# MoE tail reworked: the overflow path for experts with more than 128 tokens runs after the final norm and adds into the token-major PSUM accumulators

A Trainium2 kernel in Tile, reviewed for correctness before it was run.

## The reference

~~~python
import math
import jax
import jax.numpy as jnp
from jax import lax
import numpy as np
D_MODEL = 1024
BATCH = 1
SEQ = 256
DEPTH = 2
MEM_LEN = 256
D_RG = 1024
RG_BLOCKS = 4
RG_BLOCK = D_RG // RG_BLOCKS
RG_C = 8.0
CONV_W = 4
D_ML = 1024
ML_HEADS = 4
ML_HEAD_DIM = D_ML // ML_HEADS
ML_CHUNK = 128
D_XA = 1024
XA_HEADS = 4
XA_HEAD_DIM = D_XA // XA_HEADS
N_BRANCH = 3
N_IN = 2 * D_RG + 2 * D_ML + 2 * ML_HEADS + D_XA + N_BRANCH * D_MODEL
D_FF = 3584
N_EXPERTS = 8
TOP_K = 2
MOE_BLOCK = 128
N_DENSE = (DEPTH + 1) // 2
N_MOE = DEPTH // 2
EPS = 1e-6
kernel_name = "hybrid_rglru_mlstm_memxattn_moe"
def rms_norm(x, g):
    xf = x.astype(jnp.float32)
    y = xf * lax.rsqrt(jnp.mean(xf * xf, axis=-1, keepdims=True) + EPS)
    return (y * g.astype(jnp.float32)).astype(x.dtype)
def causal_dwconv(x, w, b):
    C = x.shape[-1]
    y = lax.conv_general_dilated(
        x, w[:, None, :].astype(x.dtype), window_strides=(1,),
        padding=[(w.shape[0] - 1, 0)], dimension_numbers=("NWC", "WIO", "NWC"),
        feature_group_count=C)
    return y + b
def block_diag(x, w):
    G, bi, bo = w.shape
    xs = x.reshape(*x.shape[:-1], G, bi)
    return jnp.einsum("...gi,gio->...go", xs, w).reshape(*x.shape[:-1], G * bo)
def split_columns(z):
    sizes = [D_RG, D_RG, D_ML, D_ML, ML_HEADS, ML_HEADS, D_XA, N_BRANCH * D_MODEL]
    out = []
    off = 0
    for s in sizes:
        out.append(z[..., off:off + s])
        off += s
    return out
def rg_lru(x, w_a, b_a, w_x, b_x, lam):
    xf = x.astype(jnp.float32)
    r = jax.nn.sigmoid(block_diag(x, w_a).astype(jnp.float32) + b_a.astype(jnp.float32))
    i = jax.nn.sigmoid(block_diag(x, w_x).astype(jnp.float32) + b_x.astype(jnp.float32))
    log_a = -RG_C * r * jax.nn.softplus(-lam.astype(jnp.float32))
    a = jnp.exp(log_a)
    b_term = jnp.sqrt(-jnp.expm1(2.0 * log_a)) * (i * xf)
    def combine(left, right):
        a1, b1 = left
        a2, b2 = right
        return a1 * a2, a2 * b1 + b2
    _, h = lax.associative_scan(combine, (a, b_term), axis=1)
    return h.astype(x.dtype)
def mlstm_chunkwise(q, k, v, i_pre, f_pre):
    B, S, H, d = q.shape
    L = ML_CHUNK
    NC = S // L
    def to_chunks(t):
        t = t.reshape(B, NC, L, H, *t.shape[3:])
        return jnp.moveaxis(t, (1, 3), (0, 2))
    qc, kc, vc = to_chunks(q), to_chunks(k), to_chunks(v)
    ic = to_chunks(i_pre)
    lfc = to_chunks(jax.nn.log_sigmoid(f_pre))
    causal = jnp.tril(jnp.ones((L, L), dtype=bool))
    def step(carry, inp):
        C, n, m = carry
        qb, kb, vb, ib, lf = inp
        b = jnp.cumsum(lf, axis=-1)
        g = b + m[..., None]
        D = b[..., :, None] - b[..., None, :] + ib[..., None, :]
        D = jnp.where(causal, D, -jnp.inf)
        m_row = jnp.maximum(g, jnp.max(D, axis=-1))
        W = jnp.exp(D - m_row[..., None]) * jnp.einsum("bhjd,bhsd->bhjs", qb, kb)
        inter = jnp.exp(g - m_row)
        num = inter[..., None] * jnp.einsum("bhjk,bhkv->bhjv", qb, C) + jnp.einsum("bhjs,bhsv->bhjv", W, vb)
        den = inter * jnp.einsum("bhjk,bhk->bhj", qb, n) + jnp.sum(W, axis=-1)
        h = num / jnp.maximum(jnp.abs(den), jnp.exp(-m_row))[..., None]
        bL = b[..., -1]
        dL = bL[..., None] - b + ib
        m_new = jnp.maximum(bL + m, jnp.max(dL, axis=-1))
        decay = jnp.exp(bL + m - m_new)
        wL = jnp.exp(dL - m_new[..., None])
        C_new = decay[..., None, None] * C + jnp.einsum("bhs,bhsk,bhsv->bhkv", wL, kb, vb)
        n_new = decay[..., None] * n + jnp.einsum("bhs,bhsk->bhk", wL, kb)
        return (C_new, n_new, m_new), h
    init = (jnp.zeros((B, H, d, d), jnp.float32), jnp.zeros((B, H, d), jnp.float32),
            jnp.zeros((B, H), jnp.float32))
    _, hc = lax.scan(step, init, (qc, kc, vc, ic, lfc))
    return jnp.moveaxis(hc, (0, 2), (1, 3)).reshape(B, S, H, d)
def mlstm_branch(u, o_pre, i_pre, f_pre, conv_w, conv_b, w_q, w_k, w_v, b_i, b_f, norm_g):
    B, S, _ = u.shape
    c = jax.nn.silu(causal_dwconv(u, conv_w, conv_b))
    q = block_diag(c, w_q).reshape(B, S, ML_HEADS, ML_HEAD_DIM).astype(jnp.float32)
    k = block_diag(c, w_k).reshape(B, S, ML_HEADS, ML_HEAD_DIM).astype(jnp.float32) * (ML_HEAD_DIM ** -0.5)
    v = block_diag(u, w_v).reshape(B, S, ML_HEADS, ML_HEAD_DIM).astype(jnp.float32)
    ig = i_pre.astype(jnp.float32) + b_i.astype(jnp.float32)
    fg = f_pre.astype(jnp.float32) + b_f.astype(jnp.float32)
    h = mlstm_chunkwise(q, k, v, ig, fg)
    o = jax.nn.sigmoid(o_pre.astype(jnp.float32)).reshape(B, S, ML_HEADS, ML_HEAD_DIM)
    h = o * h
    h = h * lax.rsqrt(jnp.mean(h * h, axis=-1, keepdims=True) + EPS)
    return (h.reshape(B, S, D_ML) * norm_g.astype(jnp.float32)).astype(u.dtype)
def memory_attention(q, mem_n, w_kv):
    B, S, _ = q.shape
    M = mem_n.shape[1]
    kv = (mem_n @ w_kv).reshape(B, M, 2, XA_HEADS, XA_HEAD_DIM)
    k, v = kv[:, :, 0], kv[:, :, 1]
    qh = q.reshape(B, S, XA_HEADS, XA_HEAD_DIM)
    s = jnp.einsum("bshd,bmhd->bhsm", qh, k).astype(jnp.float32) * (XA_HEAD_DIM ** -0.5)
    p = jax.nn.softmax(s, axis=-1).astype(q.dtype)
    o = jnp.einsum("bhsm,bmhd->bshd", p, v)
    return o.reshape(B, S, D_XA)
def swiglu(x, w1, w3, w2):
    return (jax.nn.silu(x @ w1) * (x @ w3)) @ w2
def moe_swiglu(x2, router_w, router_b, w1, w3, w2):
    T, D = x2.shape
    logits = (x2 @ router_w).astype(jnp.float32) + router_b.astype(jnp.float32)
    top_val, top_idx = lax.top_k(logits, TOP_K)
    gates = jax.nn.softmax(top_val, axis=-1).astype(x2.dtype)
    A = T * TOP_K
    e_flat = top_idx.reshape(A).astype(jnp.int32)
    g_flat = gates.reshape(A)
    tok_flat = jnp.arange(A, dtype=jnp.int32) // TOP_K
    order = jnp.argsort(e_flat)
    e_sorted = e_flat[order]
    tok_sorted = tok_flat[order]
    g_sorted = g_flat[order]
    counts = jnp.bincount(e_flat, length=N_EXPERTS).astype(jnp.int32)
    padded = ((counts + MOE_BLOCK - 1) // MOE_BLOCK) * MOE_BLOCK
    start = jnp.cumsum(counts) - counts
    pend = jnp.cumsum(padded)
    pstart = pend - padded
    dest = pstart[e_sorted] + (jnp.arange(A, dtype=jnp.int32) - start[e_sorted])
    P = A + N_EXPERTS * MOE_BLOCK
    NB = P // MOE_BLOCK
    buf_tok = jnp.zeros((P,), jnp.int32).at[dest].set(tok_sorted)
    buf_g = jnp.zeros((P,), x2.dtype).at[dest].set(g_sorted)
    blk_start = jnp.arange(NB, dtype=jnp.int32) * MOE_BLOCK
    blk_e = jnp.minimum(jnp.searchsorted(pend, blk_start, side="right"), N_EXPERTS - 1).astype(jnp.int32)
    def expert_block(args):
        tok_b, e_b = args
        xb = x2[tok_b]
        return swiglu(xb, w1[e_b], w3[e_b], w2[e_b])
    y_blk = lax.map(expert_block, (buf_tok.reshape(NB, MOE_BLOCK), blk_e))
    y = y_blk.reshape(P, D) * buf_g[:, None]
    return jnp.zeros((T, D), x2.dtype).at[buf_tok].add(y)
def setup_inputs(seed: int = 0) -> dict:
    key = jax.random.key(seed)
    ks = iter(jax.random.split(key, 48))
    f32 = jnp.float32
    def nrm(shape, scale):
        return jax.random.normal(next(ks), shape, f32) * scale
    def gain(shape):
        return 1.0 + nrm(shape, 0.05)
    res_scale = (2.0 * DEPTH) ** -0.5
    u = jax.random.uniform(next(ks), (DEPTH, D_RG), f32, minval=0.9, maxval=0.999)
    p = u ** (1.0 / RG_C)
    rg_lambda = jnp.log(p) - jnp.log1p(-p)
    ml_b_f = jnp.linspace(3.0, 6.0, ML_HEADS, dtype=f32)[None, :] + nrm((DEPTH, ML_HEADS), 0.1)
    return {
        "x": nrm((BATCH, SEQ, D_MODEL), 1.0),
        "mem": nrm((BATCH, MEM_LEN, D_MODEL), 1.0),
        "norm_mix_g": gain((DEPTH, D_MODEL)),
        "w_in": nrm((DEPTH, D_MODEL, N_IN), D_MODEL ** -0.5),
        "conv_rg_w": nrm((DEPTH, CONV_W, D_RG), CONV_W ** -0.5),
        "conv_rg_b": nrm((DEPTH, D_RG), 0.02),
        "rg_w_a": nrm((DEPTH, RG_BLOCKS, RG_BLOCK, RG_BLOCK), RG_BLOCK ** -0.5),
        "rg_b_a": nrm((DEPTH, D_RG), 0.1),
        "rg_w_x": nrm((DEPTH, RG_BLOCKS, RG_BLOCK, RG_BLOCK), RG_BLOCK ** -0.5),
        "rg_b_x": nrm((DEPTH, D_RG), 0.1),
        "rg_lambda": rg_lambda,
        "conv_ml_w": nrm((DEPTH, CONV_W, D_ML), CONV_W ** -0.5),
        "conv_ml_b": nrm((DEPTH, D_ML), 0.02),
        "ml_w_q": nrm((DEPTH, ML_HEADS, ML_HEAD_DIM, ML_HEAD_DIM), ML_HEAD_DIM ** -0.5),
        "ml_w_k": nrm((DEPTH, ML_HEADS, ML_HEAD_DIM, ML_HEAD_DIM), ML_HEAD_DIM ** -0.5),
        "ml_w_v": nrm((DEPTH, ML_HEADS, ML_HEAD_DIM, ML_HEAD_DIM), ML_HEAD_DIM ** -0.5),
        "ml_b_i": nrm((DEPTH, ML_HEADS), 0.1),
        "ml_b_f": ml_b_f,
        "ml_norm_g": gain((DEPTH, D_ML)),
        "mem_norm_g": gain((DEPTH, D_MODEL)),
        "w_kv": nrm((DEPTH, D_MODEL, 2 * D_XA), D_MODEL ** -0.5),
        "w_br_rg": nrm((DEPTH, D_RG, D_MODEL), D_RG ** -0.5),
        "w_br_ml": nrm((DEPTH, D_ML, D_MODEL), D_ML ** -0.5),
        "w_br_xa": nrm((DEPTH, D_XA, D_MODEL), D_XA ** -0.5),
        "b_merge": nrm((DEPTH, N_BRANCH * D_MODEL), 0.1),
        "w_out": nrm((DEPTH, D_MODEL, D_MODEL), D_MODEL ** -0.5 * res_scale),
        "norm_ffn_g": gain((DEPTH, D_MODEL)),
        "ffn_w1": nrm((N_DENSE, D_MODEL, D_FF), D_MODEL ** -0.5),
        "ffn_w3": nrm((N_DENSE, D_MODEL, D_FF), D_MODEL ** -0.5),
        "ffn_w2": nrm((N_DENSE, D_FF, D_MODEL), D_FF ** -0.5 * res_scale),
        "router_w": nrm((N_MOE, D_MODEL, N_EXPERTS), D_MODEL ** -0.5),
        "router_b": nrm((N_MOE, N_EXPERTS), 0.01),
        "moe_w1": nrm((N_MOE, N_EXPERTS, D_MODEL, D_FF), D_MODEL ** -0.5),
        "moe_w3": nrm((N_MOE, N_EXPERTS, D_MODEL, D_FF), D_MODEL ** -0.5),
        "moe_w2": nrm((N_MOE, N_EXPERTS, D_FF, D_MODEL), D_FF ** -0.5 * res_scale),
        "final_norm_g": gain((D_MODEL,)),
    }
def reference(x, mem, norm_mix_g, w_in, conv_rg_w, conv_rg_b, rg_w_a, rg_b_a, rg_w_x, rg_b_x,
              rg_lambda, conv_ml_w, conv_ml_b, ml_w_q, ml_w_k, ml_w_v, ml_b_i, ml_b_f, ml_norm_g,
              mem_norm_g, w_kv, w_br_rg, w_br_ml, w_br_xa, b_merge, w_out, norm_ffn_g,
              ffn_w1, ffn_w3, ffn_w2, router_w, router_b, moe_w1, moe_w3, moe_w2, final_norm_g):
    B, S, D = x.shape
    for l in range(DEPTH):
        h = rms_norm(x, norm_mix_g[l])
        z = h @ w_in[l]
        a_x, a_y, m_u, m_o, m_i, m_f, xa_q, gate_pre = split_columns(z)
        xa_c = causal_dwconv(a_x, conv_rg_w[l], conv_rg_b[l])
        y_rg = rg_lru(xa_c, rg_w_a[l], rg_b_a[l], rg_w_x[l], rg_b_x[l], rg_lambda[l]) * jax.nn.gelu(a_y)
        y_ml = mlstm_branch(m_u, m_o, m_i, m_f, conv_ml_w[l], conv_ml_b[l], ml_w_q[l], ml_w_k[l],
                            ml_w_v[l], ml_b_i[l], ml_b_f[l], ml_norm_g[l])
        mem_n = rms_norm(mem, mem_norm_g[l])
        y_xa = memory_attention(xa_q, mem_n, w_kv[l])
        gates = jax.nn.sigmoid((gate_pre + b_merge[l]).astype(jnp.float32)).astype(x.dtype)
        gates = gates.reshape(B, S, N_BRANCH, D)
        merged = (gates[:, :, 0] * (y_rg @ w_br_rg[l])
                  + gates[:, :, 1] * (y_ml @ w_br_ml[l])
                  + gates[:, :, 2] * (y_xa @ w_br_xa[l]))
        x = x + merged @ w_out[l]
        h2 = rms_norm(x, norm_ffn_g[l])
        j = l // 2
        if l % 2 == 0:
            f = swiglu(h2, ffn_w1[j], ffn_w3[j], ffn_w2[j])
        else:
            f = moe_swiglu(h2.reshape(B * S, D), router_w[j], router_b[j],
                           moe_w1[j], moe_w3[j], moe_w2[j]).reshape(B, S, D)
        x = x + f
    return rms_norm(x, final_norm_g)
_drawn_inputs = setup_inputs
def setup_inputs(seed=0):
    import zlib
    import numpy as np
    out = dict(_drawn_inputs(seed))
    spreads = {}
    factors = {'rg_b_a': 25.764,
     'rg_b_x': 14.311,
     'ml_b_i': 200.0,
     'mem_norm_g': 7.505,
     'router_b': 13.319,
     'conv_rg_b': 3.409,
     'conv_ml_b': 4.557,
     'ml_norm_g': 3.371}
    for name, (base, spread) in spreads.items():
        noise = np.random.default_rng([zlib.crc32(name.encode()), seed]).standard_normal(out[name].shape)
        drawn = base * np.exp(spread * noise) if base else spread * noise
        out[name] = jnp.asarray(drawn.astype(out[name].dtype))
    for name, factor in factors.items():
        out[name] = (out[name] * factor).astype(out[name].dtype)
    return out
~~~

## The kernel before

This version deadlocked:

~~~text
DeadlockException: Deadlock detected!
Tile u3320_19051 (needed by I-19032, BassTileConditionalBlock from kernel.py::840) is waiting for a slot of tag 'u' of pool 'up' (bufs=10); only 4 of that tag's slots are held (by Xh2975_17596, Xl2976_17597, hth1480_11417, htl1481_11418), but this control-flow block can't start until as many are free as its body uses.
If the tiles on a line above must be live at the same time, raise bufs= for their tag or give some of them another tag.
  line 983, in kernel: with tile.TileContext(nc) as tc:
~~~

Parts that the change does not touch are left out, as marked.

~~~python
from contextlib import ExitStack
import concourse.bass as bass
import concourse.tile as tile
from concourse import mybir
from concourse._compat import with_exitstack
F32 = mybir.dt.float32
F32R = mybir.dt.float32r
I32 = mybir.dt.int32
U32 = mybir.dt.uint32
AF = mybir.ActivationFunctionType
OP = mybir.AluOpType
AX = mybir.AxisListType
P = 128
T = 256
D = 1024
KB = D // P
L = 2
H = 4
HD = 256
FF = 3584
NF = FF // 512
NE = 8
EPS = 1e-6
BIG = 1.0e4
RAWS = 6
PARTS = 5
PAD = 128
WS_AT = (16, 48)
WM_AT = (0, 0)
EVERY = 3
AHEAD = ((1, 0, 0), (3, 0, 0), (1, 0, 1), (3, 0, 1), (2, 0, 0))
PER = 160
(V_NORM, V_RGW, V_RGB, V_BA, V_BX, V_LAM, V_MLW, V_MLB, V_MLG, V_MEMG, V_BM, V_FFN) = (
    0, 8, 40, 48, 56, 64, 72, 104, 112, 120, 128, 152)
V_FIN = L * PER
V_BI = V_FIN + 8
V_RB = V_BI + 8 * L
NV = V_RB + NE
C_ID, C_TS, C_TI, C_MB, C_IO = 0, 128, 256, 384, 512
NC_ = C_IO + T
S_Q, S_U, S_AX, S_AY, S_G, S_K, S_BR, S_OUT = 0, 2, 4, 6, 8, 14, 16, 22
@with_exitstack
def trunk(ctx, tc, xT, memT, vecs, consts, lin, linm, gif, bdw, rtw, f1, f3, f2, e1, e3, e2, fing, out):
    nc = tc.nc
    cp = ctx.enter_context(tc.tile_pool(name="cp", bufs=1))
    up = ctx.enter_context(tc.tile_pool(name="up", bufs=10))
    wp = ctx.enter_context(tc.tile_pool(name="wp", bufs=2))
    gp = ctx.enter_context(tc.tile_pool(name="gp", bufs=2))
    sp = ctx.enter_context(tc.tile_pool(name="sp", bufs=2))
    pp = ctx.enter_context(tc.tile_pool(name="pp", bufs=4, space=bass.MemoryType.PSUM))
# ... lines 51 to 66 left out
    def unit(dt=F32, shape=(P, KB, T), name="u"):
        return up.tile(list(shape), dt, tag="u", name=nm(name))
    def bank(tag="mm"):
        return pp.tile([P, 512], F32, tag=tag, name=nm(tag))
    def small(shape, tag, dt=F32, bufs=2):
        return sp.tile(list(shape), dt, tag=tag, name=nm(tag), bufs=bufs)
    def scr(shape, dt=F32):
        return small(shape, "t2", dt, bufs=3)
    act = nc.scalar.activation
    dve = nc.vector
    stt = nc.vector.scalar_tensor_tensor
    vec = cp.tile([P, NV], F32, name="vec")
    con = cp.tile([P, NC_], F32, name="con")
    x = cp.tile([P, KB, T], F32, name="x")
    ident = con[:, C_ID:C_ID + P]
    ones = cp.tile([P, P], F32, name="ones")
    gfin = cp.tile([P, D], F32, name="gfin")
    def lcol(l, off, b):
        return vec[:, l * PER + off + b:l * PER + off + b + 1]
    def mm(o, lhsT, rhs, start, stop, **kw):
        nc.tensor.matmul(o, lhsT, rhs, start=start, stop=stop, **kw)
    def transpose(o, i):
        n = i.shape[0]
        nc.tensor.transpose(o, i, con[0:n, C_ID:C_ID + n])
    def passes(o, wh, wl, xh, xl, first, last, **kw):
        mm(o, wh, xh, first, False, **kw)
        mm(o, wh, xl, False, False, **kw)
# ... lines 94 to 97 left out
    def wload(src):
        halves = []
        for hf in range(2):
            raw = wp.tile(list(src.shape)[1:], F32, tag="raw", name=nm("raw"), bufs=RAWS)
# ... lines 102 to 104 left out
    def half(shape, tag, at):
        return view(wp.tile([P, 1024 + PAD], F32R, tag=tag, name=nm(tag), bufs=PARTS), shape, at)
# ... lines 107 to 111 left out
    def gated(shape):
        return [gp.tile(list(shape), F32R, tag=tag, name=nm(tag), bufs=2) for tag in ("gh_", "gl_")]
    def ws_half(raw, xh, xl, ps):
        for h in range(2):
            wh, wl = wsplit(raw[:, h * 4:(h + 1) * 4], WS_AT)
# ... lines 117 to 252 left out
    def bd_load(i, l):
        raw = wp.tile([P, 4, 2, 256], F32, tag="raw", name=nm("raw"), bufs=RAWS)
# ... lines 255 to 260 left out
    def bd_cm(w, g, s):
        ps = bank("ax")
        for j in range(2):
            c = slice(j * P, (j + 1) * P)
            for ib in range(2):
                passes(ps[:, j * T:(j + 1) * T], w[0][:, g, ib, c], w[1][:, g, ib, c], s[0][:, ib], s[1][:, ib],
                       ib == 0, ib == 1)
        return ps
    def bd_tm(ps, w, g, s, t, j):
        tk = slice(t * P, (t + 1) * P)
        for ib in range(2):
            passes(ps[:, j * 256:(j + 1) * 256], s[0][:, ib, tk], s[1][:, ib, tk], w[0][:, g, ib], w[1][:, g, ib],
                   ib == 0, ib == 1)
    def rg_a(l):
# ... lines 275 to 277 left out
        o = small((P, 8), "lmo")
        stt(n, lam, -1.0, lam, op0=OP.mult, op1=OP.max)
        act(t, n, AF.Exp, scale=-1.0)
        log1p(o, t, (P, 8), "lp")
        dve.tensor_scalar(n, lam, -1.0, 0.0, op0=OP.mult, op1=OP.max)
        dve.tensor_add(o, o, n)
        dve.tensor_scalar_mul(o, o, 8.0)
        return o
    def rglru(l, ax):
# ... lines 287 to 292 left out
        for gg in range(0, 4, 2):
            ws_ = [wsplit(w[:, gg:gg + 2], WS_AT) for w in raws]
            for g in range(2):
                b0 = 2 * (gg + g)
                s2 = pair(xc[:, b0:b0 + 2])
                for w, dst, bo in ((ws_[0], r, V_BA), (ws_[1], i, V_BX)):
                    ps = bd_cm(w, g, s2)
                    for j in range(2):
                        act(dst[:, b0 + j], ps[:, j * T:(j + 1) * T], AF.Sigmoid, bias=lcol(l, bo, b0 + j))
                dve.tensor_mul(i[:, b0:b0 + 2], i[:, b0:b0 + 2], xc[:, b0:b0 + 2])
        dve.tensor_tensor(r, r, sp8[:, :, None].to_broadcast([P, KB, T]), op=OP.mult)
        a = unit(name="a")
        act(a, r, AF.Exp, scale=-1.0)
        act(r, r, AF.Tanh)
        for hf in range(2):
            s = slice(hf * 4, hf * 4 + 4)
            dve.tensor_mul(xc[:, s], a[:, s], a[:, s])
            stt(r[:, s], xc[:, s], 1.0, r[:, s], op0=OP.add, op1=OP.mult)
            act(r[:, s], r[:, s], AF.Sqrt)
            dve.tensor_mul(i[:, s], r[:, s], i[:, s])
            for b in range(hf * 4, hf * 4 + 4):
                dve.tensor_tensor_scan(xc[:, b], a[:, b], i[:, b], 0.0, op0=OP.mult, op1=OP.add)
        return xc
    def rg_out(l, xc, ay, yh, yl):
        for s in (slice(0, 4), slice(4, 8)):
            dve.tensor_mul(xc[:, s], xc[:, s], ay[:, s])
            split(yh[:, s], yl[:, s], xc[:, s])
    def mlstm(l, u, zps, o, yh, yl):
# ... lines 321 to 329 left out
        ls = small((P, 2, H), "zl")
        stt(n, zf, -1.0, zf, op0=OP.mult, op1=OP.max)
        act(t, n, AF.Exp, scale=-1.0)
        log1p(ls, t, (P, 2, H), "lz")
        stt(ls, zf, 0.0, ls, op0=OP.min, op1=OP.subtract)
        pb = bank("ax")
        mm(pb[:, 0:8], con[:, C_TI:C_TI + P], ls.rearrange("p c h -> p (c h)"), True, True)
        bb = small((P, 2, H), "zb")
        dve.tensor_copy(bb, pb[:, 0:8].rearrange("p (c h) -> p c h", c=2))
# ... lines 339 to 346 left out
        M = small((4, 256), "zM", bufs=1)
        m1 = small((4, 2), "zm1", bufs=1)
        dve.tensor_tensor_scan(M[:, 0:128], aT[:, 0:128], aT[:, 0:128], 0.0, op0=OP.max, op1=OP.max)
        dve.tensor_add(m1[:, 0:1], aT[:, 383:384], M[:, 127:128])
        dve.tensor_scalar_mul(m1[:, 1:2], M[:, 127:128], -1.0)
        dve.tensor_tensor_scan(M[:, 128:256], aT[:, 128:256], aT[:, 128:256], m1[:, 0:1], op0=OP.max, op1=OP.max)
        rw = small((4, 256), "zrw", bufs=1)
        act(rw[:, 0:128], aT[:, 0:128], AF.Exp, bias=m1[:, 1:2])
        act(rw[:, 128:256], M[:, 128:256], AF.Exp, bias=m1[:, 0:1], scale=-1.0)
        pt = bank("ax")
        transpose(pt[:, 0:4], M[:, 0:128])
        transpose(pt[:, 4:8], M[:, 128:256])
        transpose(pt[:, 8:12], rw[:, 0:128])
        transpose(pt[:, 12:16], rw[:, 128:256])
        em = small((P, 2, H), "zem")
        dve.tensor_add(em, bb, pt[:, 0:8].rearrange("p (c h) -> p c h", c=2))
        act(em, em, AF.Exp, scale=-1.0)
        wi = small((P, 2, H), "zwi")
        dve.tensor_copy(wi, pt[:, 8:16].rearrange("p (c h) -> p c h", c=2))
        cv = unit(name="cv")
        conv(cv, u, l, V_MLW, V_MLB)
        for b in range(0, KB, 2):
            act(cv[:, b:b + 2], cv[:, b:b + 2], AF.Silu)
        qT = unit(name="qT")
        kT = unit(name="mkT")
        kt = unit(shape=(P, D), name="kt")
        raws = (bd_load(2, l), bd_load(3, l))
        for gg in range(0, 4, 2):
            wq, wk = [wsplit(w[:, gg:gg + 2], WS_AT) for w in raws]
            pk = bank("ax")
            for g in range(2):
                b0 = 2 * (gg + g)
                s2 = pair(cv[:, b0:b0 + 2])
                ps = bd_cm(wq, g, s2)
                act(qT[:, b0:b0 + 2], ps.rearrange("p (b t) -> p b t", b=2), AF.Copy)
                ps = bd_cm(wk, g, s2)
                act(kT[:, b0:b0 + 2], ps.rearrange("p (b t) -> p b t", b=2), AF.Copy, scale=1.0 / 16.0)
                bd_tm(pk, wk, g, s2, 0, g)
            act(kt[:, gg * 256:(gg + 2) * 256], pk, AF.Copy, scale=1.0 / 16.0)
        v = unit(shape=(P, 2, D), name="mv")
        raw = bd_load(4, l)
        for gg in range(0, 4, 2):
            wv = wsplit(raw[:, gg:gg + 2], WS_AT)
            pv = [bank("ax"), bank("ax")]
            for g in range(2):
                b0 = 2 * (gg + g)
                s2 = pair(u[:, b0:b0 + 2])
                for t in range(2):
                    bd_tm(pv[t], wv, g, s2, t, g)
            for t in range(2):
                act(v[:, t, gg * 256:(gg + 2) * 256], pv[t], AF.Copy)
# ... lines 398 to 400 left out
        for h in range(H):
            dve.tensor_scalar_mul(kt[:, h * 256:(h + 1) * 256], kt[:, h * 256:(h + 1) * 256], wi[:, 0, h:h + 1])
            ps = bank("ax")
            for d in range(2):
                kw = kt[:, h * 256 + d * P:h * 256 + (d + 1) * P]
                mm(ps[:, d * 256:(d + 1) * 256], kw, v[:, 0, h * 256:(h + 1) * 256], True, True)
                mm(pn[:, 2 * h + d:2 * h + d + 1], kw, ones[:, 0:1], True, True)
            act(Cs[:, h], ps.rearrange("p (d v) -> p d v", d=2), AF.Copy)
        dve.tensor_copy(ns, pn[:, 0:8])
        den = small((P, 2, H), "zden", bufs=1)
        WT = []
        pden = bank("ax")
        for c in range(2):
            tk = slice(c * P, (c + 1) * P)
            pM = bank("ax")
            for h in range(H):
                mm(pM[:, h * P:(h + 1) * P], con[0:4, C_ID + h:C_ID + h + 1].to_broadcast([4, P]), M[:, tk], True, True)
            E = scr((P, H, P))
            for h in range(H):
                stt(E[:, h], pM[:, h * P:(h + 1) * P], a[:, c, h:h + 1], con[:, C_MB:C_MB + P],
                    op0=OP.subtract, op1=OP.max)
            act(E, E, AF.Exp, scale=-1.0)
            pS = bank("ax")
# ... lines 424 to 428 left out
            for h in range(H):
                mm(pden[:, c * H + h:c * H + h + 1], E[:, h], ones[:, 0:1], True, True)
        for h in range(H):
            for d in range(2):
# ... lines 433 to 436 left out
        dve.tensor_add(den[:, 1], den[:, 1], dI)
        stt(den, den, -1.0, den, op0=OP.mult, op1=OP.max)
        dve.tensor_max(den, den, em)
        dve.reciprocal(den, den)
        ss = small((P, 2 * H), "zss")
        for c in range(2):
            for g in range(0, H, 2):
                ps = bank("ax")
                for j in range(2):
                    mm(ps[:, j * 256:(j + 1) * 256], WT[c][:, g + j], v[:, c, (g + j) * 256:(g + j + 1) * 256], True, True)
                src = ps
                if c == 1:
                    pi = bank("ax")
                    for j in range(2):
                        for d in range(2):
                            mm(pi[:, j * 256:(j + 1) * 256], qT[:, 2 * (g + j) + d, P:2 * P], Cs[:, g + j, d], d == 0, d == 1)
                    hI = scr((P, 512))
                    for j in range(2):
                        act(hI[:, j * 256:(j + 1) * 256], pi[:, j * 256:(j + 1) * 256], AF.Copy,
# ... lines 456 to 458 left out
                for j in range(2):
                    h = g + j
                    oh = o[:, c, h * 256:(h + 1) * 256]
                    stt(oh, src[:, j * 256:(j + 1) * 256], den[:, c, h:h + 1], oh, op0=OP.mult, op1=OP.mult)
                    jk = scr((P, 256))
                    act(jk, oh, AF.Square, accum_out=ss[:, c * H + h:c * H + h + 1])
        rs = small((P, 2 * H), "zrs")
# ... lines 466 to 470 left out
        for b in range(0, KB, 2):
# ... lines 472 to 475 left out
            for j in range(2):
                g = lcol(l, V_MLG, b + j)
                act(yh[:, b + j], ps[:, j * T:(j + 1) * T], AF.Copy, scale=g)
                stt(yl[:, b + j], ps[:, j * T:(j + 1) * T], g, yh[:, b + j].bitcast(F32), op0=OP.mult, op1=OP.subtract)
    def merge(l, br, hh, hl, yh, yl, mg, first):
        for s in range(2):
            rg = wload(lin[l, S_G + 2 * br + s])
            rb = wload(lin[l, S_BR + 2 * br + s])
            for hf in range(2):
                b = s * 4 + hf * 2
                pg = bank()
                ws_half(rg[hf], hh, hl, pg)
                sg = scr((P, 2, T))
                for j in range(2):
                    act(sg[:, j], pg[:, j * T:(j + 1) * T], AF.Sigmoid, bias=lcol(l, V_BM + 8 * br, b + j))
                pb = bank()
                ws_half(rb[hf], yh, yl, pb)
                pb3 = pb.rearrange("p (b t) -> p b t", b=2)
                if first:
                    dve.tensor_mul(mg[:, b:b + 2], sg, pb3)
                else:
                    dve.tensor_mul(sg, sg, pb3)
                    dve.tensor_add(mg[:, b:b + 2], mg[:, b:b + 2], sg)
    def mixer(l, kv, hh, hl, before, after):
# ... lines 500 to 537 left out
        mg = unit(name="mg")
        merge(l, 2, hh, hl, xh, xl, mg, True)
        rh = unit(F32R, name="rgh")
        rl = unit(F32R, name="rgl")
        rg_out(l, xc, ay, rh, rl)
        merge(l, 1, hh, hl, mh, ml, mg, False)
        merge(l, 0, hh, hl, rh, rl, mg, False)
        if l == 0:
            nonlocal st
# ... lines 547 to 551 left out
        before(mg)
        raws = [wload(lin[l, S_OUT + s]) for s in range(2)]
        for b in range(0, KB, 2):
            ps = bank()
# ... lines 556 to 558 left out
    def ffn(l, hh, hl):
        ys = [bank("ax") for _ in range(4)]
        def second(c, gs):
            raw = wload(f2[c])
            for j in range(4):
                wh, wl = wsplit(raw[j // 2][:, j % 2], WS_AT)
                gh, gl = gs[j // 2]
                for d in range(KB):
                    o = ys[d // 2][:, (d % 2) * T:(d % 2 + 1) * T]
                    passes(o, wh[:, d * P:(d + 1) * P], wl[:, d * P:(d + 1) * P], gh[:, j % 2], gl[:, j % 2],
                           c == 0 and j == 0 and d % 2 == 0, c == NF - 1 and j == 3, skip_group_check=True)
        pend = None
        for c in range(NF):
            r1 = wload(f1[c])
            r3 = wload(f3[c])
            gs = []
            for hf in range(2):
                p1 = bank()
                ws_half(r1[hf], hh, hl, p1)
                s1 = scr((P, 512))
                act(s1, p1, AF.Silu)
                p3 = bank()
                ws_half(r3[hf], hh, hl, p3)
                dve.tensor_mul(s1, s1, p3)
                gh, gl = gated((P, 2, T))
                split(gh, gl, s1.rearrange("p (b t) -> p b t", b=2))
                gs.append((gh, gl))
            if pend is not None:
# ... lines 587 to 589 left out
        for d in range(0, KB, 2):
            dve.tensor_add(x[:, d:d + 2], x[:, d:d + 2], ys[d // 2].rearrange("p (b t) -> p b t", b=2))
    def moe_in(l):
        rw = small((P, KB, NE), "gw", bufs=1)
        nc.scalar.dma_start(rw, rtw)
        for b in range(KB):
            dve.tensor_scalar_mul(rw[:, b], rw[:, b], lcol(l, V_FFN, b))
        ss = small((P, 2, 2), "mss", bufs=1)
        pl = bank()
        xt = [[bank("ax") for _ in range(2)] for _ in range(2)]
        def after(b0):
            for b in (b0, b0 + 1):
                for t in range(2):
                    tk = slice(t * P, (t + 1) * P)
                    transpose(xt[t][b // 4][:, (b % 4) * P:(b % 4 + 1) * P], x[:, b, tk])
                    mm(pl[:, t * NE:(t + 1) * NE], x[:, b, tk], rw[:, b], b == 0 and t == 0, b == KB - 1,
                       skip_group_check=True)
            if b0 % 4 == 2:
                for t in range(2):
                    jk = scr((P, 512))
                    act(jk, xt[t][b0 // 4], AF.Square, accum_out=ss[:, t, b0 // 4:b0 // 4 + 1])
        return pl, xt, ss, after
    def moe(l, pl, xt, ss):
        count = [0]
        ahead = {}
        comb = []
        def eload(w, e, c, every):
            if (w, e, c) in ahead:
                return ahead.pop((w, e, c))
            src = (e1, e2, e3)[w - 1][e, c]
            halves = []
            for hf in range(2):
                count[0] += 1
                shape = list(src.shape)[1:]
                if count[0] % every == 0:
                    raw = unit(shape=shape, name="rawu")
                else:
                    raw = wp.tile(shape, F32, tag="raw", name=nm("raw"), bufs=RAWS)
                nc.sync.dma_start(raw, src[hf])
                halves.append(raw)
            return halves
        for key in AHEAD:
# ... lines 632 to 635 left out
        recip_sqrt(r, ss[:, :, 0], 1.0 / D, (P, 2))
        lg = small((P, 2, NE), "lg", bufs=1)
        v8 = small((P, 2, 8), "v8", bufs=1)
        i8 = small((P, 2, 8), "i8", U32, bufs=1)
        fi = small((P, 2, 8), "fi", bufs=1)
        rb = vec[:, V_RB:V_RB + NE]
        for t in range(2):
            stt(lg[:, t], pl[:, t * NE:(t + 1) * NE], r[:, t:t + 1], rb, op0=OP.mult, op1=OP.add)
            dve.max(v8[:, t], lg[:, t])
            dve.max_index(i8[:, t], v8[:, t], lg[:, t])
        dve.tensor_copy(fi, i8)
        mask = small((P, 2, NE), "mk", bufs=1)
        ge = small((P, 2, NE), "ge", bufs=1)
        o1 = small((P, 2, NE), "o1", bufs=1)
        io = con[:, C_IO:C_IO + NE]
        for t in range(2):
            dve.tensor_scalar(mask[:, t], io, fi[:, t, 0:1], None, op0=OP.is_equal)
            dve.tensor_scalar(o1[:, t], io, fi[:, t, 1:2], None, op0=OP.is_equal)
        dve.tensor_add(mask, mask, o1)
        pc = bank()
        ts_ = con[:, C_TS:C_TS + P]
        mm(pc[:, 0:16], ts_, mask.rearrange("p t e -> p (t e)"), True, False, skip_group_check=True)
        mm(pc[:, 8:16], ones, mask[:, 0], False, True, skip_group_check=True)
        pm = small((P, 2, NE), "pm", bufs=1)
        stt(pm, pc[:, 0:16].rearrange("p (t e) -> p t e", t=2), 1.0, mask, op0=OP.add, op1=OP.mult)
        dve.tensor_scalar_add(pm, pm, -1.0)
        hth = unit(F32R, (P, 2, D), "hth")
        htl = unit(F32R, (P, 2, D), "htl")
        for t in range(2):
            for g in range(2):
                o = slice(g * 512, (g + 1) * 512)
                act(hth[:, t, o], xt[t][g], AF.Copy, scale=r[:, t:t + 1])
                stt(htl[:, t, o], xt[t][g], r[:, t:t + 1], hth[:, t, o].bitcast(F32), op0=OP.mult, op1=OP.subtract)
        gt = small((P, 2, 2), "gt", bufs=1)
        gd = small((P, 2, 1), "gd", bufs=1)
# ... lines 671 to 675 left out
        for t in range(2):
            dve.tensor_sub(ge[:, t], mask[:, t], o1[:, t])
            dve.tensor_scalar_mul(ge[:, t], ge[:, t], gt[:, t, 0:1])
            stt(ge[:, t], o1[:, t], gt[:, t, 1:2], ge[:, t], op0=OP.mult, op1=OP.add)
        def select(sel, e, t, base):
            dve.tensor_scalar(sel, con[:, C_IO + base:C_IO + base + P], pm[:, t, e:e + 1], None, op0=OP.is_equal)
        def counts():
            pc = bank()
            for t in range(2):
                mm(pc[:, 0:8], ones, mask[:, t], t == 0, t == 1)
            cnt = small((P, 16), "cnt", bufs=1)
            cnti = small((P, 16), "cnti", I32, bufs=1)
            dve.tensor_copy(cnt[:, 0:8], pc[:, 0:8])
            dve.tensor_reduce(cnt[:, 8:9], cnt[:, 0:8], op=OP.max, axis=AX.X)
            dve.tensor_copy(cnti[:, 0:9], cnt[:, 0:9])
            return cnti
        def gather(pr):
            sel = scr((P, 2, 2, P), F32R)
            for t in range(2):
                for j in range(2):
                    select(sel[:, t, j], 2 * pr + j, t, 0)
            xh = unit(F32R, (P, KB, 256), "Xh")
            xl = unit(F32R, (P, KB, 256), "Xl")
            for b in range(0, KB, 2):
                ps = bank()
                for j in range(2):
                    o = ps[:, j * 256:(j + 1) * 256]
                    for n, src in enumerate((hth, htl)):
                        for t in range(2):
                            mm(o, src[:, t, (b + j) * P:(b + j + 1) * P], sel[:, t].rearrange("p e c -> p (e c)"),
                               n == 0 and t == 0, n == 1 and t == 1)
                for j in range(2):
                    o = ps[:, j * 256:(j + 1) * 256]
                    g = lcol(l, V_FFN, b + j)
                    act(xh[:, b + j], o, AF.Copy, scale=g)
                    stt(xl[:, b + j], o, g, xh[:, b + j].bitcast(F32), op0=OP.mult, op1=OP.subtract)
            return xh, xl, sel
        def scatter(pr, sel):
# ... lines 714 to 717 left out
            for j in range(2):
                for t in range(2):
                    transpose(ps[:, j * T + t * P:j * T + (t + 1) * P], sel[:, t, j].bitcast(F32))
                for t in range(2):
                    mm(pg[:, j:j + 1], sel[:, t, j].bitcast(F32), ge[:, t, 2 * pr + j:2 * pr + j + 1], t == 0, t == 1)
            act(sT, ps.rearrange("p (e t) -> p e t", e=2), AF.Copy)
            dve.tensor_copy(gs, pg[:, 0:2])
            return sT, gs
        def wm(raw, xh, xl, cs, ps):
            for q in range(4):
                wh, wl = wsplit(raw[q // 2][:, (q % 2) * 2:(q % 2 + 1) * 2], WM_AT)
                for k in range(2):
                    kk = q * 2 + k
                    passes(ps, xh[:, kk, cs], xl[:, kk, cs], wh[:, k], wl[:, k], kk == 0, kk == KB - 1)
        def second(e, c, gT, ys, sc):
            raw = eload(2, e, c, EVERY)
            gh, gl = gT
            for j in range(4):
                wh, wl = wsplit(raw[j // 2][:, j % 2], WM_AT)
                for n in range(2):
                    passes(ys[n], gh[:, j], gl[:, j], wh[:, n * 512:(n + 1) * 512], wl[:, n * 512:(n + 1) * 512],
                           c == 0 and j == 0, c == NF - 1 and j == 3)
            if c == NF - 1:
                comb.append((e, ys, sc))
        def gated_split(e, ys, gs):
            yu = unit(F32R, (P, 2, 2, 512))
            yh, yl = yu[:, 0], yu[:, 1]
            g = gs[:, e % 2:e % 2 + 1]
            for n in range(2):
                act(yh[:, n], ys[n], AF.Copy, scale=g)
                stt(yl[:, n], ys[n], g, yh[:, n].bitcast(F32), op0=OP.mult, op1=OP.subtract)
            return yh, yl
        def combine(e, ys, sc):
            sT, gs = sc
            yh, yl = gated_split(e, ys, gs)
            for d in range(0, KB, 2):
                ps = bank()
                for j in range(2):
                    n, q = divmod(d + j, 4)
                    o = ps[:, j * T:(j + 1) * T]
                    mm(o, yl[:, n, q * P:(q + 1) * P], sT[:, e % 2], True, False)
                    mm(o, yh[:, n, q * P:(q + 1) * P], sT[:, e % 2], False, True)
                dve.tensor_add(x[:, d:d + 2], x[:, d:d + 2], ps.rearrange("p (b t) -> p b t", b=2))
        def tokens(t, tag):
            accs = [bank(tag), bank(tag)]
            for b in range(KB):
                transpose(accs[b // 4][:, (b % 4) * P:(b % 4 + 1) * P], x[:, b, t * P:(t + 1) * P])
            return accs
        def last(e, ys, sc, accs):
            sT, gs = sc
            yh, yl = gated_split(e, ys, gs)
            fs = small((P, 2, 2), "mss", bufs=1)
            for n in range(2):
                for y in (yh, yl):
                    for t in range(2):
                        mm(accs[t][n], sT[:, e % 2, t * P:(t + 1) * P], y[:, n], False, y is yl, skip_group_check=True)
                for t in range(2):
                    jk = scr((P, 512))
                    act(jk, accs[t][n], AF.Square, accum_out=fs[:, t, n:n + 1])
            y = unit(shape=(P, 2, D), name="y")
            for t in range(2):
                fr = small((P, 1), "fr")
                dve.tensor_add(fr, fs[:, t, 0:1], fs[:, t, 1:2])
                recip_sqrt(fr, fr, 1.0 / D, (P, 1))
                for n in range(2):
                    o = slice(n * 512, (n + 1) * 512)
                    stt(y[:, t, o], accs[t][n], fr, gfin[:, o], op0=OP.mult, op1=OP.mult)
                    (nc.sync if n == 0 else nc.scalar).dma_start(out[t, :, o], y[:, t, o])
        def overflow(e):
            s2 = scr((P, 2, P), F32R)
            for t in range(2):
                select(s2[:, t], e, t, P)
            x2 = unit(shape=(P, KB, P))
            for b in range(0, KB, 4):
                ps = bank("ax")
                for j in range(4):
                    o = ps[:, j * P:(j + 1) * P]
                    for n, src in enumerate((hth, htl)):
                        for t in range(2):
                            mm(o, src[:, t, (b + j) * P:(b + j + 1) * P], s2[:, t], n == 0 and t == 0, n == 1 and t == 1)
                for j in range(4):
                    dve.tensor_scalar_mul(x2[:, b + j], ps[:, j * P:(j + 1) * P], lcol(l, V_FFN, b + j))
            s2T = scr((P, T))
            ps = bank("ax")
            for t in range(2):
                transpose(ps[:, t * P:(t + 1) * P], s2[:, t].bitcast(F32))
            for t in range(2):
                mm(ps[:, T:T + 1], s2[:, t].bitcast(F32), ge[:, t, e:e + 1], t == 0, t == 1)
            g2 = small((P, 1), "g2", bufs=1)
            dve.tensor_copy(s2T, ps[:, 0:T])
            dve.tensor_copy(g2, ps[:, T:T + 1])
            ys = [bank("ax"), bank("ax")]
            for c in range(NF):
                r1 = wload(e1[e, c])
                r3 = wload(e3[e, c])
                r2 = wload(e2[e, c])
                p1 = bank()
                p3 = bank()
                for raw, o in ((r1, p1), (r3, p3)):
                    for k in range(KB):
                        mm(o, x2[:, k], raw[k // 4][:, k % 4], k == 0, k == KB - 1)
                s1 = scr((P, 512))
                act(s1, p1, AF.Silu)
                dve.tensor_mul(s1, s1, p3)
                pt = bank()
                for j in range(4):
                    transpose(pt[:, j * P:(j + 1) * P], s1[:, j * P:(j + 1) * P])
                gT = scr((P, 4, P))
                dve.tensor_copy(gT, pt.rearrange("p (j c) -> p j c", j=4))
                for j in range(4):
                    for n in range(2):
                        mm(ys[n], gT[:, j], r2[j // 2][:, j % 2, n * 512:(n + 1) * 512], c == 0 and j == 0, c == NF - 1 and j == 3)
            yo = unit(shape=(P, D))
            for n in range(2):
                dve.tensor_scalar_mul(yo[:, n * 512:(n + 1) * 512], ys[n], g2)
            for d in range(0, KB, 2):
                ps = bank()
                for j in range(2):
                    mm(ps[:, j * T:(j + 1) * T], yo[:, (d + j) * P:(d + j + 1) * P], s2T, True, True)
                dve.tensor_add(x[:, d:d + 2], x[:, d:d + 2], ps.rearrange("p (b t) -> p b t", b=2))
        def rest():
            mx = nc.values_load(cnti[0:1, 8:9], min_val=0, max_val=T)
            with tc.If(mx > P):
                for e in range(NE):
                    ce = nc.values_load(cnti[0:1, e:e + 1], min_val=0, max_val=T)
                    with tc.If(ce > P):
                        overflow(e)
        pend = sc = None
        X = gather(0)
        for e in range(NE):
            if e % 2 == 0 and e:
                X = Xn
            xh, xl, sel = X
            cs = slice((e % 2) * P, (e % 2 + 1) * P)
            ys = None
            if e == NE - 1:
                rest()
            for c in range(NF):
                r1 = eload(1, e, c, EVERY)
                r3 = eload(3, e, c, EVERY)
                p1 = bank()
                wm(r1, xh, xl, cs, p1)
                s1 = scr((P, 512))
                act(s1, p1, AF.Silu)
                p3 = bank()
                wm(r3, xh, xl, cs, p3)
                dve.tensor_mul(s1, s1, p3)
                if pend is not None:
                    second(*pend)
                if c == 1 and comb:
                    combine(*comb.pop())
                if c == 0:
                    ys = [bank("ax"), bank("ax")]
                if c == 2 and e % 2 == 0:
                    sc = scatter(e // 2, sel)
                if c == 4 and e % 2 == 1 and e < NE - 1:
                    Xn = gather(e // 2 + 1)
                if c == 2 and e == 0:
                    cnti = counts()
                pt = bank()
                for j in range(4):
                    transpose(pt[:, j * P:(j + 1) * P], s1[:, j * P:(j + 1) * P])
                gh, gl = gated((P, 4, P))
                split(gh, gl, pt.rearrange("p (j c) -> p j c", j=4))
                pend = (e, c, (gh, gl), ys, sc)
                if e == NE - 1 and c == 4:
                    early = tokens(0, "ax")
        warm = small((P, 2), "warm", bufs=1)
        act(warm, s1[:, 0:2], AF.Sqrt, bias=eps, scale=0.0)
        second(*pend)
        last(*comb.pop(), (early, tokens(1, "mm")))
    eps = sp.tile([P, PAD], F32, name="eps", tag="eps", bufs=1)[:, 0:1]
    dve.memset(eps, EPS)
    dve.memset(ones, 1.0)
    nc.sync.dma_start(vec, vecs)
    m = mem_load(0)
    st = mem_split(0, m)
    kv_slab(0, st, 0)
    nc.sync.dma_start(x, xT)
    nc.sync.dma_start(con, consts)
    hh, hl = norm_split(x, lambda b: lcol(0, V_NORM, b))
    for i in range(1, 4):
        kv_slab(0, st, i)
    kv = st[5:]
    for l in range(L):
        if l == 1:
            hh, hl = norm_split(x, lambda b: lcol(l, V_NORM, b))
            kv_slab(1, st, 2)
            kv_slab(1, st, 3)
        if l == 0:
            mixer(l, kv, hh, hl, lambda mg: None, lambda b: None)
        else:
            hold = []
            def before(mg):
                warm = small((P, 2), "warm", bufs=1)
                act(warm, mg[:, 0, 0:2], AF.Sqrt, bias=eps, scale=0.0)
                hold.extend(moe_in(1))
            mixer(l, kv, hh, hl, before, lambda b: hold[3](b))
        if l == 0:
            hh, hl = norm_split(x, lambda b: lcol(0, V_FFN, b))
            kv_slab(1, st, 0)
            kv_slab(1, st, 1)
            ffn(0, hh, hl)
            kv = st[5:]
        else:
            moe(1, *hold[:3])
_SHAPE = (1, T, D)
def _lay(inputs):
    import numpy as np
    a = {k: np.asarray(v) for k, v in inputs.items()}
    f = np.float32
    def cm(m):
        return np.ascontiguousarray(m.T.reshape(KB, P, -1).transpose(1, 0, 2))
    def cols(v):
        return v.reshape(-1, P).T
    def ws(w):
# ... lines 934 to 942 left out
    for l in range(L):
        for k in ("norm_mix_g", "conv_rg_w", "conv_rg_b", "rg_b_a", "rg_b_x", "rg_lambda", "conv_ml_w", "conv_ml_b",
                  "ml_norm_g", "mem_norm_g", "b_merge", "norm_ffn_g"):
            vs.append(cols(a[k][l].reshape(-1)))
    vs.append(cols(a["final_norm_g"]))
    rows = [x for l in range(L) for x in (a["ml_b_i"][l], a["ml_b_f"][l])] + [a["router_b"][0]]
    vs.append(np.broadcast_to(np.concatenate(rows)[None], (P, 8 * L + NE)))
    vecs = np.ascontiguousarray(np.concatenate(vs, 1))
    i = np.arange(P)
# ... lines 952 to 965 left out
    return {
        "xT": cm(a["x"][0]), "memT": cm(a["mem"][0]), "vecs": vecs, "consts": c(consts), "lin": np.stack(lin),
        "linm": np.stack(linm), "gif": np.stack(gif), "bdw": np.stack(bdw),
        "rtw": c(a["router_w"][0].reshape(KB, P, NE).transpose(1, 0, 2)),
        "f1": c(ws(a["ffn_w1"][0])), "f3": c(ws(a["ffn_w3"][0])), "f2": c(wd(a["ffn_w2"][0])),
        "e1": np.stack([wm(m) for m in a["moe_w1"][0]]), "e3": np.stack([wm(m) for m in a["moe_w3"][0]]),
        "e2": np.stack([wd(m) for m in a["moe_w2"][0]]),
        "fing": c(np.broadcast_to(a["final_norm_g"][None], (P, D))),
    }
def kernel(**inputs):
# ... lines 976 to 978 left out
    arrays = _lay(inputs)
    nc = bacc.Bacc("TRN2", target_bir_lowering=False, num_devices=1, dynamic_dma_scratch_size=2048)
    args = [nc.dram_tensor(k, v.shape, mybir.dt.from_np(v.dtype), kind="ExternalInput").ap() for k, v in arrays.items()]
    args.append(nc.dram_tensor("out", (2, P, D), F32, kind="ExternalOutput").ap())
    with tile.TileContext(nc) as tc:
        trunk(tc, *args)
    r = run_bass_kernel_spmd(nc, [arrays], core_ids=[0])
# ... lines 986 to 988 left out
~~~

## The change

The conditional overflow pass used to sit before the last expert, where its block could not get slots of tag `u`. It now runs after the common path has finished. `last` only accumulates expert 7 into the token-major banks, and `finish` does the final norm and the store. If some expert holds more than 128 tokens, the block adds the missing rows straight into those banks and calls `finish` again. The overflow body is reshaped to need only two `ax` and two `mm` banks at a time, with `yo` accumulated in SBUF.

~~~diff
--- before.py
+++ after.py
@@ -765,13 +765,15 @@
             return accs
         def last(e, ys, sc, accs):
             sT, gs = sc
             yh, yl = gated_split(e, ys, gs)
-            fs = small((P, 2, 2), "mss", bufs=1)
             for n in range(2):
                 for y in (yh, yl):
                     for t in range(2):
                         mm(accs[t][n], sT[:, e % 2, t * P:(t + 1) * P], y[:, n], False, y is yl, skip_group_check=True)
+        def finish(accs):
+            fs = small((P, 2, 2), "mss", bufs=1)
+            for n in range(2):
                 for t in range(2):
                     jk = scr((P, 512))
                     act(jk, accs[t][n], AF.Square, accum_out=fs[:, t, n:n + 1])
             y = unit(shape=(P, 2, D), name="y")
@@ -782,77 +784,16 @@
                 for n in range(2):
                     o = slice(n * 512, (n + 1) * 512)
                     stt(y[:, t, o], accs[t][n], fr, gfin[:, o], op0=OP.mult, op1=OP.mult)
                     (nc.sync if n == 0 else nc.scalar).dma_start(out[t, :, o], y[:, t, o])
-        def overflow(e):
-            s2 = scr((P, 2, P), F32R)
-            for t in range(2):
-                select(s2[:, t], e, t, P)
-            x2 = unit(shape=(P, KB, P))
-            for b in range(0, KB, 4):
-                ps = bank("ax")
-                for j in range(4):
-                    o = ps[:, j * P:(j + 1) * P]
-                    for n, src in enumerate((hth, htl)):
-                        for t in range(2):
-                            mm(o, src[:, t, (b + j) * P:(b + j + 1) * P], s2[:, t], n == 0 and t == 0, n == 1 and t == 1)
-                for j in range(4):
-                    dve.tensor_scalar_mul(x2[:, b + j], ps[:, j * P:(j + 1) * P], lcol(l, V_FFN, b + j))
-            s2T = scr((P, T))
-            ps = bank("ax")
-            for t in range(2):
-                transpose(ps[:, t * P:(t + 1) * P], s2[:, t].bitcast(F32))
-            for t in range(2):
-                mm(ps[:, T:T + 1], s2[:, t].bitcast(F32), ge[:, t, e:e + 1], t == 0, t == 1)
-            g2 = small((P, 1), "g2", bufs=1)
-            dve.tensor_copy(s2T, ps[:, 0:T])
-            dve.tensor_copy(g2, ps[:, T:T + 1])
-            ys = [bank("ax"), bank("ax")]
-            for c in range(NF):
-                r1 = wload(e1[e, c])
-                r3 = wload(e3[e, c])
-                r2 = wload(e2[e, c])
-                p1 = bank()
-                p3 = bank()
-                for raw, o in ((r1, p1), (r3, p3)):
-                    for k in range(KB):
-                        mm(o, x2[:, k], raw[k // 4][:, k % 4], k == 0, k == KB - 1)
-                s1 = scr((P, 512))
-                act(s1, p1, AF.Silu)
-                dve.tensor_mul(s1, s1, p3)
-                pt = bank()
-                for j in range(4):
-                    transpose(pt[:, j * P:(j + 1) * P], s1[:, j * P:(j + 1) * P])
-                gT = scr((P, 4, P))
-                dve.tensor_copy(gT, pt.rearrange("p (j c) -> p j c", j=4))
-                for j in range(4):
-                    for n in range(2):
-                        mm(ys[n], gT[:, j], r2[j // 2][:, j % 2, n * 512:(n + 1) * 512], c == 0 and j == 0, c == NF - 1 and j == 3)
-            yo = unit(shape=(P, D))
-            for n in range(2):
-                dve.tensor_scalar_mul(yo[:, n * 512:(n + 1) * 512], ys[n], g2)
-            for d in range(0, KB, 2):
-                ps = bank()
-                for j in range(2):
-                    mm(ps[:, j * T:(j + 1) * T], yo[:, (d + j) * P:(d + j + 1) * P], s2T, True, True)
-                dve.tensor_add(x[:, d:d + 2], x[:, d:d + 2], ps.rearrange("p (b t) -> p b t", b=2))
-        def rest():
-            mx = nc.values_load(cnti[0:1, 8:9], min_val=0, max_val=T)
-            with tc.If(mx > P):
-                for e in range(NE):
-                    ce = nc.values_load(cnti[0:1, e:e + 1], min_val=0, max_val=T)
-                    with tc.If(ce > P):
-                        overflow(e)
         pend = sc = None
         X = gather(0)
         for e in range(NE):
             if e % 2 == 0 and e:
                 X = Xn
             xh, xl, sel = X
             cs = slice((e % 2) * P, (e % 2 + 1) * P)
             ys = None
-            if e == NE - 1:
-                rest()
             for c in range(NF):
                 r1 = eload(1, e, c, EVERY)
                 r3 = eload(3, e, c, EVERY)
                 p1 = bank()
@@ -879,14 +820,76 @@
                     transpose(pt[:, j * P:(j + 1) * P], s1[:, j * P:(j + 1) * P])
                 gh, gl = gated((P, 4, P))
                 split(gh, gl, pt.rearrange("p (j c) -> p j c", j=4))
                 pend = (e, c, (gh, gl), ys, sc)
-                if e == NE - 1 and c == 4:
+                if e == NE - 1 and c == 3:
                     early = tokens(0, "ax")
         warm = small((P, 2), "warm", bufs=1)
         act(warm, s1[:, 0:2], AF.Sqrt, bias=eps, scale=0.0)
         second(*pend)
-        last(*comb.pop(), (early, tokens(1, "mm")))
+        accs = early, tokens(1, "mm")
+        last(*comb.pop(), accs)
+        finish(accs)
+        def overflow(e):
+            s2 = scr((P, 2, P), F32R)
+            for t in range(2):
+                select(s2[:, t], e, t, P)
+            x2 = unit(shape=(P, KB, P))
+            for b in range(0, KB, 4):
+                ps = bank("ax")
+                for j in range(4):
+                    o = ps[:, j * P:(j + 1) * P]
+                    for n, src in enumerate((hth, htl)):
+                        for t in range(2):
+                            mm(o, src[:, t, (b + j) * P:(b + j + 1) * P], s2[:, t], n == 0 and t == 0, n == 1 and t == 1)
+                for j in range(4):
+                    dve.tensor_scalar_mul(x2[:, b + j], ps[:, j * P:(j + 1) * P], lcol(l, V_FFN, b + j))
+            s2T = scr((P, T))
+            ps = bank("ax")
+            for t in range(2):
+                transpose(ps[:, t * P:(t + 1) * P], s2[:, t].bitcast(F32))
+            for t in range(2):
+                mm(ps[:, T:T + 1], s2[:, t].bitcast(F32), ge[:, t, e:e + 1], t == 0, t == 1)
+            g2 = small((P, 1), "g2", bufs=1)
+            dve.tensor_copy(s2T, ps[:, 0:T])
+            dve.tensor_copy(g2, ps[:, T:T + 1])
+            yo = unit(shape=(P, D))
+            for c in range(NF):
+                r1 = wload(e1[e, c])
+                r3 = wload(e3[e, c])
+                r2 = wload(e2[e, c])
+                p1 = bank()
+                p3 = bank()
+                for raw, o in ((r1, p1), (r3, p3)):
+                    for k in range(KB):
+                        mm(o, x2[:, k], raw[k // 4][:, k % 4], k == 0, k == KB - 1)
+                s1 = scr((P, 512))
+                act(s1, p1, AF.Silu)
+                dve.tensor_mul(s1, s1, p3)
+                pt = bank("ax")
+                for j in range(4):
+                    transpose(pt[:, j * P:(j + 1) * P], s1[:, j * P:(j + 1) * P])
+                gT = scr((P, 4, P))
+                dve.tensor_copy(gT, pt.rearrange("p (j c) -> p j c", j=4))
+                for n in range(2):
+                    ps = bank("ax")
+                    cols = slice(n * 512, (n + 1) * 512)
+                    for j in range(4):
+                        mm(ps, gT[:, j], r2[j // 2][:, j % 2, cols], j == 0, j == 3)
+                    if c == 0:
+                        dve.tensor_scalar_mul(yo[:, cols], ps, g2)
+                    else:
+                        stt(yo[:, cols], ps, g2, yo[:, cols], op0=OP.mult, op1=OP.add)
+            for t in range(2):
+                for n in range(2):
+                    mm(accs[t][n], s2T[:, t * P:(t + 1) * P], yo[:, n * 512:(n + 1) * 512], False, True, skip_group_check=True)
+        mx = nc.values_load(cnti[0:1, 8:9], min_val=0, max_val=T)
+        with tc.If(mx > P):
+            for e in range(NE):
+                ce = nc.values_load(cnti[0:1, e:e + 1], min_val=0, max_val=T)
+                with tc.If(ce > P):
+                    overflow(e)
+            finish(accs)
     eps = sp.tile([P, PAD], F32, name="eps", tag="eps", bufs=1)[:, 0:1]
     dve.memset(eps, EPS)
     dve.memset(ones, 1.0)
     nc.sync.dma_start(vec, vecs)
~~~

## The check

The check is the build for the chip, then a run in the instruction-level simulator with its race detector on. The run must end, and the outputs must be finite and agree with the reference within bounds. The ways it can end:

A. it passes
B. a data race: two accesses to the same memory (SBUF, PSUM or DRAM) that nothing orders, a PSUM bank conflict among them
C. a semaphore race: a wait that different increments can meet, or an increment or clear that is not ordered with a wait and can change what the wait sees
D. deadlock or hang: instructions wait on each other for ever, whether the build finds the cycle, the simulator stops, or the run times out
E. NaN or inf turns up in an output or on the way
F. wrong values: finite, but they differ from the reference by more than the check allows
G. a read of memory that was never written or still holds another tile's data, or an access out of bounds
H. the build refuses the kernel: no space, an operand or instruction that the hardware rules do not allow, or a check of the builder such as low-precision accumulation
I. the chip stops the program with an error

## The review, before the run

**Slots at the conditional block (least trusted).** The old error gives a measurement. The outer `tc.If(mx > P)` could not start with 4 of 10 `u` slots held, so 6 free slots were not enough.

The old body needed at most two `u` tiles live at once: `x2` and `yo` of one expert, one inner `If` after another. Peak liveness therefore cannot be the criterion. The body creates 8 × 2 = 16 `u` tiles, and a demand counted from those and capped at `bufs` would be 10.

The new position frees `Xh` and `Xl`, but `overflow` still reads `hth` and `htl` through `enumerate((hth, htl))`. Both stay held until the block is done, so at most 8 slots are free. The new body creates 8 × (`x2`, `yo`) plus `y` from `finish(accs)`, which is 17 tiles. Under the same criterion it waits for 10 and can get 8.

PSUM has become tighter. Each of `ax` and `mm` has 4 banks.
- `early = tokens(0, "ax")` holds two `ax` banks and `tokens(1, "mm")` holds two `mm` banks.
- The block writes `accs` in `mm(accs[t][n], s2T...)` and reads them in `finish(accs)`, so they cannot be released before it.
- Per expert the body opens 2 + 1 + 7 × 3 = 24 `ax` tiles and 14 `mm` tiles.
- In program order two of each are enough, because `pt` is released after the `gT` copy. If demand is counted by tiles up to `bufs`, the block waits for 4 and 4 and finds 2 and 2.

The holders are operands of the waiting block, so nothing can free them. The escape is a scheduler that discounts slots held by tiles the block itself uses. Then 8, 2 and 2 would suffice, and removing `Xh` and `Xl` would be the complete cure.

**PSUM written-bits.** `tokens` puts four fp32 transposes into each bank, and `last` then accumulates with `start=False`. The Trainium skill's PSUM page says a first-flag write clears the bits of the whole bank in the quadrants it touches. If every transpose carries that flag, only the last 128 columns would add and the other 384 would be overwritten. The helper passes no flag, so this stays open. The change did not introduce it.

**Early tokens at c == 3.** Expert 6 reaches `comb` when `second` runs at e = 7, c = 0, and `combine` updates `x` at c = 1. The transposes at c = 3 therefore see experts 0 to 6. At that point `ax` holds `ys` of expert 7 (2) and `early` (2); `ys` of expert 6 is gone. That fits 4 banks.

**Order around `accs`.** The first `finish` reads `accs` before the conditional matmuls write them, and Tile orders that pair by access. The two stores to `out` have the same dependence. No manual semaphores exist in this code.

**Overflow arithmetic.** `s2T` is [slot, token] and `yo` is [slot, D], so the product is token-major and matches `accs[t][n]`. `yo` is written at `c == 0` before `stt` reads it, and `g2` is applied once per chunk. The path is sound if taken. With 512 assignments over 8 experts the mean is 64, so it is unlikely to run, but it must still be built.

**Other tags.** In program order `t2` peaks at two (`s2T` with `s1`, then with `gT`) of 3, and `raw` at six of 6. `mss` has one slot, whose earlier holder `ss` is done. `cnti` lives from expert 0 and is written before `values_load`. Closures over `accs`, `cnti` and `finish` resolve.

The build is the likely place to stop: the block's own operands occupy slots of three tags it also allocates from.

A 0.28, B 0.02, C 0.01, D 0.53, E 0.01, F 0.10, G 0.02, H 0.02, I 0.01

Forecast: D

## The result

The version gave wrong values.

~~~text
output 0 (1, 256, 1024): relative error 1.002e+00 (under 2e-2 is asked for); farthest at (0, 136, 916): -8.902003288269043 for -4.3979811668396
~~~

## The repair

A later version passed the same check. Against the failing version:

~~~diff
--- before.py
+++ after.py
@@ -755,19 +755,20 @@
                 for j in range(2):
                     n, q = divmod(d + j, 4)
                     o = ps[:, j * T:(j + 1) * T]
                     mm(o, yl[:, n, q * P:(q + 1) * P], sT[:, e % 2], True, False)
                     mm(o, yh[:, n, q * P:(q + 1) * P], sT[:, e % 2], False, True)
                 dve.tensor_add(x[:, d:d + 2], x[:, d:d + 2], ps.rearrange("p (b t) -> p b t", b=2))
         def tokens(t, tag):
             accs = [bank(tag), bank(tag)]
             for b in range(KB):
-                transpose(accs[b // 4][:, (b % 4) * P:(b % 4 + 1) * P], x[:, b, t * P:(t + 1) * P])
+                mm(accs[b // 4][:, (b % 4) * P:(b % 4 + 1) * P], x[:, b, t * P:(t + 1) * P], ident, b % 4 == 0, False,
+                   is_transpose=True, skip_group_check=True)
             return accs
         def last(e, ys, sc, accs):
             sT, gs = sc
             yh, yl = gated_split(e, ys, gs)
             for n in range(2):
                 for y in (yh, yl):
                     for t in range(2):
                         mm(accs[t][n], sT[:, e % 2, t * P:(t + 1) * P], y[:, n], False, y is yl, skip_group_check=True)
         def finish(accs):
~~~

## Why

**The cause.** `tokens` fills each accumulator bank with four fp32 transposes through the helper, `transpose(accs[b // 4][:, (b % 4) * P:(b % 4 + 1) * P], ...)`. The helper takes no start argument, so all four calls carry the same flag. The result and the repair point to the first-matmul flag.

The Trainium skill's PSUM page says such a write clears the written-bits of the whole 2 KiB bank in the quadrants it covers, not the data. It then sets the bits of its own columns. The events in one bank are:

1. The transposes for `b % 4` = 0, 1 and 2 write columns 0 to 383. The one for `b % 4 == 3` then clears the bank's bits and sets only those of columns 384 to 511. All 512 columns still hold the right data.
2. In `last`, the `yh` matmul has `start` False. Columns 384 to 511 add. Columns 0 to 383 have clear bits, so they are overwritten and their bits set.
3. The `yl` matmul adds everywhere.

Three quarters of each row thus lose `x`, meaning the residual stream and experts 0 to 6. They keep only expert 7's share, which is zero for a token not routed to expert 7.

**The numbers.** Element (0, 136, 916) lies in `accs[1][1]`, at column 916 − 512 = 404 of its bank, among the columns that survive. It is wrong because `finish` takes the mean square over a row that, if the token is not routed to expert 7, is mostly zero. With about a quarter of the energy left, the RMS halves and the surviving values double: 8.902 / 4.398 = 2.02.

In such a row, the lost columns are off by their full size and the kept ones by about their own size. If the metric is a ratio of norms, that gives about 1.0, against the reported 1.002. Rows routed to expert 7 differ somewhat.

**Why it shows now.** The earlier version already had these transposes and the `False` matmuls, but it stopped at the build with a deadlock and produced no values. The change let the kernel run; it did not create the fault.

**The repair.** Its only hunk writes the transpose as `mm(..., ident, b % 4 == 0, False, is_transpose=True, ...)`. The start flag is set once per bank. The three later transposes find clear bits, overwrite, and set their own, so `last` finds all 512 columns set and adds. This is a cure.

`ident` is the operand the helper already used for 128 partitions, and `is_transpose=True` keeps the mode. `skip_group_check=True` by its name concerns a group check, not the values. The reworked `overflow`, the split into `last` and `finish`, and the move to `c == 3` stay unchanged in the version that passed, so they are not the cause.

**Not settled.** The default flag inside the transpose builder is not printed. No output shows whether the conditional block was taken. Nor is it shown how the builder counts the slots that block needs, only that this version got past the build.

## On a chip

Yes, it would do harm: the Trainium skill's PSUM page states that on trn2 a first-flag write clears the whole bank's bits, that a later matmul without it overwrites where they are clear, and that no error is raised. The output would be silently wrong in the same way. This rests on that page and on the flag inferred from the repair; no chip run is shown.

## The review in hindsight

The review worked out the exact mechanism ("only the last 128 columns would add and the other 384 would be overwritten") but gave F 0.10 and forecast D. Both sentences of "The helper passes no flag, so this stays open. The change did not introduce it." are true; what went wrong is that the review stopped there and gave the question little weight.

The question could have been narrowed from the code. The helper gives every call the same flag. Elsewhere, `pt = bank()` receives four helper transposes into a recycled bank, with no memset, after banks such as `p1` left bits set there. If the transposes follow the page's general rule, without the flag they would add onto stale sums. With the flag on every call, the fourth transpose in `tokens` clears the bits of the first three. Under that rule neither uniform flag gives right values.

That the lines were older was no comfort, because the earlier version had stopped at the build and never produced a value.

The forecast rested on "Under the same criterion it waits for 10 and can get 8", a counting rule inferred from one message. The old holders also included `Xh` and `Xl`, which expert 7 still needed after the block. The review itself called their removal a possible complete cure. The build accepted this version.

## What to carry to other kernels

When PSUM data placed by several transposes or matmuls is later accumulated onto, follow the written-bits of the whole bank, not only the data: every write with the first flag clears the bits of its neighbours' columns in the quadrants it touches. Check whether a later write to the same bank and quadrant carries the flag before the accumulation is done, remember that a transpose of 1- or 2-byte elements clears the bits whatever its flag, and check what a helper without a flag argument really passes. A version that stopped at the build says nothing about the values its older lines compute, so review those lines as new when a change first lets them run.
